# A change to a kernel

A Trainium2 kernel in Tile. Each change is traced through the code before it is run; then its result is given, and at the end why.

## The inputs

From the reference program:

~~~python
D_MODEL = 1024
BATCH = 1
SEQ = 512
DEPTH = 1
CHUNK = 64
LEFT_CHUNKS = 8
BAND = LEFT_CHUNKS + 1
N_HEADS = 16
HEAD_DIM = 64
D_ATTN = N_HEADS * HEAD_DIM
MAX_REL = 128
D_RNN = D_MODEL
N_RG_BLOCKS = 16
RG_BLOCK = D_RNN // N_RG_BLOCKS
CONV_W = 4
RG_C = 8.0
D_FF = ((8 * D_MODEL // 3 + 255) // 256) * 256
IN_COLS = 3 * D_ATTN + 2 * D_RNN + 2 * D_MODEL
EPS = 1e-6
NEG_INF = -1e30
kernel_name = "hybrid_chunked_attn_rglru_gated_block"
_drawn_inputs = setup_inputs
def setup_inputs(seed: int = 0) -> dict:
    key = jax.random.key(seed)
    ks = jax.random.split(key, 20)
    L = DEPTH
    def nrm(k, shape, fan_in):
        return jax.random.normal(k, shape, jnp.float32) * (fan_in ** -0.5)
    x = jax.random.normal(ks[0], (BATCH, SEQ, D_MODEL), jnp.float32)
    norm_mix_g = 1.0 + 0.05 * jax.random.normal(ks[1], (L, D_MODEL), jnp.float32)
    w_in = nrm(ks[2], (L, D_MODEL, IN_COLS), D_MODEL)
    b_merge = 0.01 * jax.random.normal(ks[3], (L, 2 * D_MODEL), jnp.float32)
    rel_table = 0.5 * jax.random.normal(ks[4], (L, N_HEADS, 2 * MAX_REL + 1), jnp.float32)
    w_attn_out = nrm(ks[5], (L, D_ATTN, D_MODEL), D_ATTN)
    conv_w = nrm(ks[6], (L, CONV_W, D_RNN), CONV_W)
    conv_b = 0.01 * jax.random.normal(ks[7], (L, D_RNN), jnp.float32)
    w_rg_r = nrm(ks[8], (L, N_RG_BLOCKS, RG_BLOCK, RG_BLOCK), RG_BLOCK)
    b_rg_r = 0.01 * jax.random.normal(ks[9], (L, D_RNN), jnp.float32)
    w_rg_i = nrm(ks[10], (L, N_RG_BLOCKS, RG_BLOCK, RG_BLOCK), RG_BLOCK)
    b_rg_i = 0.01 * jax.random.normal(ks[11], (L, D_RNN), jnp.float32)
    u = jax.random.uniform(ks[12], (L, D_RNN), jnp.float32, 0.9, 0.999)
    a0 = u ** (1.0 / RG_C)
    rg_lambda = jnp.log(a0) - jnp.log1p(-a0)
    w_rnn_out = nrm(ks[13], (L, D_RNN, D_MODEL), D_RNN)
    w_o = nrm(ks[14], (L, D_MODEL, D_MODEL), D_MODEL)
    norm_ffn_g = 1.0 + 0.05 * jax.random.normal(ks[15], (L, D_MODEL), jnp.float32)
    w_ffn_in = nrm(ks[16], (L, D_MODEL, 2 * D_FF), D_MODEL)
    w_ffn_out = nrm(ks[17], (L, D_FF, D_MODEL), D_FF)
    final_norm_g = 1.0 + 0.05 * jax.random.normal(ks[18], (D_MODEL,), jnp.float32)
    return {"x": x, "norm_mix_g": norm_mix_g, "w_in": w_in, "b_merge": b_merge,
            "rel_table": rel_table, "w_attn_out": w_attn_out, "conv_w": conv_w,
            "conv_b": conv_b, "w_rg_r": w_rg_r, "b_rg_r": b_rg_r, "w_rg_i": w_rg_i,
            "b_rg_i": b_rg_i, "rg_lambda": rg_lambda, "w_rnn_out": w_rnn_out, "w_o": w_o,
            "norm_ffn_g": norm_ffn_g, "w_ffn_in": w_ffn_in, "w_ffn_out": w_ffn_out,
            "final_norm_g": final_norm_g}
def setup_inputs(seed=0):
    import zlib
    import numpy as np
    out = dict(_drawn_inputs(seed))
    spreads = {}
    factors = {'norm_mix_g': 2.9,
     'b_merge': 25.827,
     'conv_b': 3.199,
     'b_rg_r': 38.212,
     'b_rg_i': 34.542,
     'norm_ffn_g': 4.39}
    for name, (base, spread) in spreads.items():
        noise = np.random.default_rng([zlib.crc32(name.encode()), seed]).standard_normal(out[name].shape)
        drawn = base * np.exp(spread * noise) if base else spread * noise
        out[name] = __import__('jax').numpy.asarray(drawn.astype(out[name].dtype))
    for name, factor in factors.items():
        out[name] = (out[name] * factor).astype(out[name].dtype)
    return out
~~~

## The kernel

This version passes the check below.

~~~python
from contextlib import ExitStack
import concourse.bass as bass
import concourse.tile as tile
from concourse import mybir
from concourse._compat import with_exitstack
from concourse.masks import make_identity
F32 = mybir.dt.float32
F32R = mybir.dt.float32r
AF = mybir.ActivationFunctionType
ALU = mybir.AluOpType
PSUM = bass.MemoryType.PSUM
P = 128
D = 1024
S = 512
KT = D // P
NT = S // P
HEADS = 16
HD = 64
DFF = 2816
FT = DFF // P
MAXREL = 128
EPS = 1e-6
NEG = -1e30
GELU_C = 0.7978845608028654
GELU_A = 0.044715
C_Q, C_K, C_V, C_XR, C_GR, C_GA, C_GB = (i * D for i in range(7))
V_CW, V_CB, V_BR, V_BI, V_LAM, V_BM, V_GF = 0, 32, 40, 48, 56, 64, 80
NV = 88
CW = 256
@with_exitstack
def block_kernel(ctx: ExitStack, tc: tile.TileContext, x, norm_mix_g, w_in, b_merge, rel_table,
                 w_attn_out, conv_w, conv_b, w_rg_r, b_rg_r, w_rg_i, b_rg_i, rg_lambda,
                 w_rnn_out, w_o, norm_ffn_g, w_ffn_in, w_ffn_out, final_norm_g, out):
    nc = tc.nc
    pe, dve, act, pool, sp = nc.tensor, nc.vector, nc.scalar, nc.gpsimd, nc.sync
    def pool_of(name, bufs=1, side="left"):
        return tc.tile_pool(name=name, bufs=bufs, side=side, reuse_waits="tile")
    def opened(name, bufs=1, side="left"):
        st = ExitStack()
        return st, st.enter_context(pool_of(name, bufs, side))
    cp = ctx.enter_context(pool_of("cp"))
    wp = ctx.enter_context(pool_of("wp", 2))
    tg_ = ctx.enter_context(pool_of("tg", 2))
    xn_stack, xnp = opened("xnT")
    nm_stack, nm = opened("norm")
    rnn_stack, rnp = opened("rnn", 1, "right")
    qk_stack, qkp = opened("qk", 3, "right")
    rw_stack, rw = opened("rw", 2, "right")
    rw2_stack, rw2 = opened("rw2", 2, "right")
    ps = ctx.enter_context(tc.tile_pool(name="ps", bufs=2, space=PSUM))
    dr = ctx.enter_context(tc.tile_pool(name="dr", bufs=1, space=bass.MemoryType.DRAM))
    def f(ap):
        return ap.bitcast(F32)
    def mm_tile(name, tag="mm"):
        return ps.tile([P, S], F32, tag=tag, bufs=4 if tag == "mm" else 2, name=name)
    def mm3(o, sh, sl, mh, ml, start, stop, parts=False):
        pe.matmul(o, sh, mh, start=start, stop=False, skip_group_check=parts)
        pe.matmul(o, sh, ml, start=False, stop=False, skip_group_check=parts)
        pe.matmul(o, sl, mh, start=False, stop=stop, skip_group_check=parts)
    def split(hi, lo, src):
        act.activation(hi, src, AF.Copy)
        dve.tensor_sub(lo, src, f(hi))
    def split_pair(o, src):
        split(o[:, 0], o[:, 1], src)
    def cols(src, col, width=CW):
        return (src, col, width)
    chunks = []
    index = {}
    strassen = [f"gb{j}" for j in range(2, KT, 2)] + [f"yb{j}" for j in range(0, KT, 2)]
    strassen += [f"f{w}{j}" for j in range(2, FT, 2) for w in "gu"]
    def plan(name, *parts, rows=0, kts=KT):
        index[name] = len(chunks)
        chunks.append((name, parts, rows, kts))
    for j in range(0, KT, 2):
        plan(f"xr{j}", cols(w_in, C_XR + j * P))
        plan(f"gr{j}", cols(w_in, C_GR + j * P))
    def plan_qk(pr):
        plan(f"qk{pr}", cols(w_in, C_Q + pr * P, P), cols(w_in, C_K + pr * P, P))
    def plan_v(gr):
        plan(f"v{gr}", cols(w_in, C_V + gr * CW))
    plan_qk(0)
    for j in range(0, KT, 2):
        plan(f"gb{j}", cols(w_in, C_GB + j * P))
    for j in range(0, KT, 2):
        plan(f"yb{j}", cols(w_rnn_out, j * P))
    plan_v(0)
    for pr in range(1, HEADS // 2):
        plan_qk(pr)
        if pr in (2, 4, 6):
            plan_v(pr // 2)
    for j in range(0, KT, 2):
        plan(f"ga{j}", cols(w_in, C_GA + j * P))
    for j in range(0, KT, 2):
        plan(f"ya{j}", cols(w_attn_out, j * P))
    for cc in range(2):
        plan(f"wo{cc}", cols(w_o, cc * S, S))
    for j in range(0, FT, 2):
        plan(f"fg{j}", cols(w_ffn_in, j * P))
        plan(f"fu{j}", cols(w_ffn_in, DFF + j * P))
    for cc in range(2):
        for k0 in range(0, FT, 4):
            plan(f"fo{cc}_{k0}", cols(w_ffn_out, cc * S, S), rows=k0 * P, kts=min(4, FT - k0))
    made = []
    whole, every = slice(0, CW), slice(0, S)
    raws = {}
    extra = {}
    def load(name, k):
        _, parts, rows, kts = chunks[index[name]]
        wide = sum(width for *_, width in parts)
        n = min(4 * CW // wide, kts - k)
        at = rows + k * P
        pl, bufs = wp, 3
        if name in strassen and name[0] == "f":
            loads[0] += 1
            pl, bufs = (room[0], 1) if loads[0] % 4 == 0 else (wp, 3)
        raw = pl.tile([P, n, wide], F32, tag="raw", bufs=bufs, name=f"raw_{name}_{k}")
        to = 0
        for src, col, width in parts:
            sp.dma_start(out=raw[:, :, to:to + width],
                         in_=src[at:at + n * P, col:col + width].rearrange("(k p) e -> p k e", p=P))
            to += width
        raws[name, k] = raw
    slots, loads = [0], [0]
    barrier = ["gb2"]
    room = [None]
    def weight_sums(name):
        for k in (0, 4):
            if (name, k) not in raws:
                load(name, k)
        r0, r1 = raws.pop((name, 0)), raws.pop((name, 4))
        a11, a21, a12, a22 = r0[:, :, 0:P], r0[:, :, P:CW], r1[:, :, 0:P], r1[:, :, P:CW]
        sc = room[0]
        s21, s34 = (pl.tile([P, 2, 4, P], F32, tag=tag, bufs=1, name=f"{tag}_{name}")
                    for pl, tag in ((tp if name[1] == "b" else sc, "s21"), (sc, "s34")))
        s2, s1, s3, s4 = s21[:, 0], s21[:, 1], s34[:, 0], s34[:, 1]
        dve.tensor_add(s1, a21, a22)
        dve.tensor_sub(s2, s1, a11)
        other = pool if name in ("fg2", "fu2", "fg4") else dve
        other.tensor_sub(s3, a11, a21)
        other.tensor_sub(s4, a12, s2)
        blocks_ = {}
        for group in ((("a11", a11), ("a12", a12)), (("s2", s2), ("s1", s1)), (("s3", s3), ("s4", s4)), (("a22", a22),)):
            pl, tag, bufs = sc, "a22", 1 if name[1] == "b" else 2
            if len(group) == 2:
                slots[0] += 1
                pl, tag, bufs = (sc, "whl", 1) if slots[0] % 5 == 0 else (wp, "whl", 4)
            o = pl.tile([P, len(group), 2, 4, P], F32R, tag=tag, bufs=bufs, name=f"whl_{name}_{group[0][0]}")
            together = group[0][0] in ("s2", "s3") and name != "fg2"
            if together:
                split(o[:, :, 0], o[:, :, 1], (s21 if group[0][0] == "s2" else s34)[:])
            for i, (key, src) in enumerate(group):
                if not together:
                    split(o[:, i, 0], o[:, i, 1], src)
                blocks_[key] = o[:, i]
        return blocks_
    def prefetch(n):
        while len(made) < min(n, len(chunks), index.get(barrier[0], len(chunks))):
            name, parts, rows, kts = chunks[len(made)]
            if name in strassen:
                made.append(weight_sums(name))
                continue
            tiles = []
            wide = sum(width for *_, width in parts)
            step = 4 * CW // wide
            for k in range(0, kts, step):
                n_ = min(step, kts - k)
                if name in extra:
                    hl = extra[name].tile([P, 2, n_, wide], F32R, tag="whl", bufs=4, name=f"whl_{name}_{k}")
                else:
                    hl = wp.tile([P, 2, n_, wide], F32R, tag="whl", bufs=4, name=f"whl_{name}_{k}")
                if (name, k) not in raws:
                    load(name, k)
                raw = raws.pop((name, k))
                if len(made) == 0 and k:
                    act.activation(hl[:, 0], raw[:], AF.Copy)
                    pool.tensor_sub(hl[:, 1], raw[:], f(hl[:, 0]))
                else:
                    split(hl[:, 0], hl[:, 1], raw[:])
                tiles.append(hl)
            made.append(lambda part, k, at, tiles=tiles, step=step: tiles[k // step][:, part, k % step, at])
    def weights(name, ahead=1):
        prefetch(index[name] + 1 + ahead)
        return made[index[name]]
    def project(o, whl, c, xs, lo=0, hi=S):
        n = len(xs)
        for k in range(n):
            at = slice(c * P, (c + 1) * P)
            mm3(o[:, lo:hi], whl(0, k, at), whl(1, k, at),
                xs[k][:, 0, lo:hi], xs[k][:, 1, lo:hi], k == 0, k == n - 1)
    def block_sums(eng, blk, t, done):
        for i, kh, half, less in ((0, 0, 1, (0, 0)), (1, 1, 1, 0), (3, 1, 0, 1), (2, 1, 1, (0, 1))):
            def terms():
                yield eng.tensor_sub, blk(kh, half, 0), None if less in (0, 1) else blk(*less, 0)
                yield eng.tensor_add, None, blk(kh, half, 1)
                if less not in (0, 1):
                    yield eng.tensor_sub, None, blk(*less, 1)
            for op, one, two in terms():
                n = len(one or two)
                for m in range(n):
                    at = slice(4 // n * m, 4 // n * (m + 1))
                    o = t[i][:, at]
                    op(o, f(one[m]) if one else o, f(two[m]) if two else t[less][:, at])
                    yield
            done(i)
            yield
    def right_side(blk_at, sums):
        out = {f"b{kh + 1}{half + 1}": lambda part, k, kh=kh, half=half: blk_at(kh, half, part, k)
               for kh in range(2) for half in range(2)}
        out.update({f"t{i + 1}": lambda part, k, i=i: sums[i][:, part, k] for i in range(4)})
        return out
    def product(o, w, b, start):
        for k in range(4):
            mm3(o, w[:, 0, k], w[:, 1, k], b(0, k), b(1, k), start and k == 0, k == 3, parts=True)
    def block_product(name, i, right, c):
        w = weights(name)
        p = ps.tile([P, 256], F32, tag="mm", bufs=4, name=f"p_{name}")
        q = ps.tile([P, 2, 256], F32, tag="st"[i % 2], bufs=2, name=f"q_{name}")
        a, b = (tg_.tile([P, 2, 256], F32, tag="tg", name=f"keep{n}_{name}") for n in "ab")
        def keep(o, src):
            act.activation(o, src, AF.Copy)
        product(p[:], w["a11"], right["b11"], True)
        keep(a[:, 0], p[:])
        product(q[:, 0], w["a12"], right["b21"], True)
        product(p[:], w["s2"], right["t2"], False)
        keep(a[:, 1], p[:])
        product(q[:, 1], w["s1"], right["t1"], True)
        keep(b[:, 0], q[:, 1])
        product(p[:], w["s3"], right["t3"], False)
        keep(b[:, 1], p[:])
        product(q[:, 1], w["s4"], right["b22"], False)
        dve.tensor_add(c[:, 3], b[:, 0], b[:, 1])
        dve.tensor_add(c[:, 0:2], q[:], a[:])
        product(p[:], w["a22"], right["t4"], False)
        keep(c[:, 2], p[:])
    xt = [nm.tile([P, D], F32, name=f"x{t}") for t in range(NT)]
    for t in range(2):
        sp.dma_start(out=xt[t][:], in_=x[t * P:(t + 1) * P, :])
    idle = tg_.tile([P, S], mybir.dt.bfloat16, tag="tg", name="idle")
    dve.memset(idle[:], 0.0)
    busy = ps.tile([P, S], F32, tag="mm", bufs=4, name="busy")
    for _ in range(16):
        pe.matmul(busy[:], idle[:, 0:P], idle[:], start=True, stop=True)
    gm_r = nm.tile([8, P], F32, name="gm_r")
    act.dma_start(out=gm_r[:], in_=norm_mix_g.rearrange("(t p) -> t p", p=P))
    ident = cp.tile([P, P], F32, name="ident")
    make_identity(nc, ident[:])
    eps_t = cp.tile([P, 1], F32, name="eps_t")
    dve.memset(eps_t[:], EPS)
    warm = cp.tile([P, 1], F32, name="warm")
    act.activation(warm[:], eps_t[:], AF.Sqrt)
    load("xr0", 0)
    load("xr0", 4)
    for t in range(2, NT):
        sp.dma_start(out=xt[t][:], in_=x[t * P:(t + 1) * P, :])
    load("gr0", 0)
    wrg_raw = []
    for name, w in (("r", w_rg_r), ("i", w_rg_i)):
        raw = nm.tile([P, 8, P], F32, name=f"wrg_raw_{name}")
        pool.memset(raw[:], 0.0)
        pairs = w.rearrange("(t two) d e -> two d t e", two=2)
        sp.dma_start(out=raw[0:64, :, 0:64], in_=pairs[0])
        sp.dma_start(out=raw[64:128, :, 64:128], in_=pairs[1])
        wrg_raw.append(raw)
    vr = nm.tile([NV, P], F32, name="vr")
    sp.dma_start(out=vr[V_CW:V_CW + 32, :], in_=conv_w.rearrange("w (t p) -> (w t) p", p=P))
    for at, vec, n in ((V_CB, conv_b, 8), (V_BR, b_rg_r, 8), (V_BI, b_rg_i, 8), (V_LAM, rg_lambda, 8), (V_BM, b_merge, 16),
                       (V_GF, norm_ffn_g, 8)):
        sp.dma_start(out=vr[at:at + n, :], in_=vec.rearrange("(t p) -> t p", p=P))
    tab = nm.tile([HEADS, 2 * MAXREL + 1], F32, name="tab")
    act.dma_start(out=tab[:], in_=rel_table)
    def rstd(ssq, name):
        sd = cp.tile([P, 1], F32, tag="sd", bufs=4, name=f"sd_{name}")
        act.activation(sd[:], ssq, AF.Sqrt, bias=eps_t[:], scale=1.0 / D)
        rs = cp.tile([P, 1], F32, tag="rs", bufs=4, name=f"rs_{name}")
        dve.reciprocal(rs[:], sd[:])
        return rs
    def norm_half(pl, src, ssq, g, dst, half, name, whole_of=None, then=None):
        xs = []
        for i in range(2):
            t = 2 * half + i
            rs = rstd(ssq[t], f"{name}{t}")
            xsc = pl.tile([P, D], F32, tag="xs", bufs=2, name=f"xs_{name}{t}")
            dve.tensor_scalar(xsc[:], src[t][:], rs[:, 0:1], None, ALU.mult)
            xs.append(xsc)
        if then:
            act.activation(warm[:], rs[:], then)
        for jp in range(0, KT, 2):
            pt = ps.tile([P, 2, 256], F32, tag="t", bufs=2, name=f"pt_{name}{half}_{jp}")
            for i in range(2):
                for j in range(2):
                    pe.transpose(pt[:, j, i * P:(i + 1) * P], xs[i][:, (jp + j) * P:(jp + j + 1) * P], ident[:])
            for j in range(2):
                jj = jp + j
                hi, lo = dst(jj, 0, half), dst(jj, 1, half)
                act.activation(hi, pt[:, j], AF.Identity, scale=g[:, jj:jj + 1])
                dve.scalar_tensor_tensor(lo, pt[:, j], g[:, jj:jj + 1], f(hi), ALU.mult, ALU.subtract)
                if whole_of:
                    act.activation(whole_of(jj, half), pt[:, j], AF.Identity, scale=g[:, jj:jj + 1])
    def features(pl, tag, name):
        t = pl.tile([P, KT, 2, S], F32R, tag=tag, name=name)
        return t, [t[:, k] for k in range(KT)]
    ssq = []
    def squares(t):
        junk = nm.tile([P, D], F32, tag="junk", bufs=1, name=f"junk{t}")
        q = cp.tile([P, 1], F32, tag="ssq", bufs=4, name=f"ssq{t}")
        act.activation(junk[:], xt[t][:], AF.Square, accum_out=q[:])
        ssq.append(q[:])
    gm_p = ps.tile([P, S], F32, tag="s", bufs=2, name="gm_p")
    pe.transpose(gm_p[:, 0:8], gm_r[:], ident[0:8, 0:8])
    gm = cp.tile([P, 8], F32, name="gm")
    act.copy(gm[:], gm_p[:, 0:8])
    xn_whole, xnT = features(xnp, "xn", "xnT")
    def xn_at(k, part, half):
        return xnT[k][:, part, half * 256:half * 256 + 256]
    squares(0)
    squares(1)
    norm_half(nm, xt, ssq, gm, xn_at, 0, "mix")
    first = {}
    def first_half(name):
        whl = weights(name, 0)
        for c in range(2):
            first[name, c] = mm_tile(f"po_{name}_{c}")
            project(first[name, c], whl, c, xnT, 0, 256)
    squares(2)
    squares(3)
    first_half("xr0")
    norm_half(nm, xt, ssq, gm, xn_at, 1, "mix")
    first_half("gr0")
    vp = ps.tile([P, S], F32, tag="t", bufs=2, name="vp")
    pe.transpose(vp[:, 0:NV], vr[:], ident[0:NV, 0:NV])
    vc = cp.tile([P, NV], F32, name="vc")
    dve.tensor_copy(vc[:], vp[:, 0:NV])
    hb = cp.tile([P, 32], F32, name="hb")
    dve.tensor_scalar(hb[:, 0:16], vc[:, V_BR:V_BR + 16], 0.5, None, ALU.mult)
    dve.tensor_scalar(hb[:, 16:32], vc[:, V_BM:V_BM + 16], 0.5, None, ALU.mult)
    gf = vc[:, V_GF:V_GF + 8]
    ext = nm.tile([HEADS, 640], F32, tag="junk", bufs=1, name="ext")
    ext_d = dr.tile([HEADS, 640], F32, name="ext_d")
    pool.tensor_copy(ext[:, 0:384], tab[:, 256:257].to_broadcast([HEADS, 384]))
    pool.tensor_copy(ext[:, 384:640], tab[:, 255::-1])
    act.dma_start(out=ext_d[:], in_=ext[:])
    def bias_tile(h):
        b = aw.tile([P, S], F32, tag="bias", bufs=2, name=f"bias{h}")
        src = ext_d[h:h + 1, 0:S]
        band = bass.AP(tensor=src.tensor, offset=src.offset, ap=[[1, P], [1, S]])
        sp.dma_start(out=b[:], in_=band)
        pool.memset(b[64:128, 448:512], NEG)
        return b
    def softplus_neg():
        lam = vc[:, V_LAM:V_LAM + 8]
        al = cp.tile([P, 8], F32, name="sp_al")
        act.activation(al[:], lam, AF.Abs)
        e = cp.tile([P, 8], F32, name="sp_e")
        act.activation(e[:], al[:], AF.Exp, scale=-1.0)
        e2 = cp.tile([P, 8], F32, name="sp_e2")
        dve.tensor_scalar(e2[:], e[:], 2.0, None, ALU.add)
        r = cp.tile([P, 8], F32, name="sp_r")
        dve.reciprocal(r[:], e2[:])
        s = cp.tile([P, 8], F32, name="sp_s")
        dve.tensor_mul(s[:], e[:], r[:])
        s2 = cp.tile([P, 8], F32, name="sp_s2")
        dve.tensor_mul(s2[:], s[:], s[:])
        poly = cp.tile([P, 8], F32, name="sp_p")
        dve.tensor_scalar(poly[:], s2[:], 1.0 / 17, 1.0 / 15, ALU.mult, ALU.add)
        for c in (13, 11, 9, 7, 5, 3):
            dve.tensor_mul(poly[:], poly[:], s2[:])
            dve.tensor_scalar(poly[:], poly[:], 1.0 / c, None, ALU.add)
        dve.tensor_mul(poly[:], poly[:], s2[:])
        dve.tensor_scalar(poly[:], poly[:], 1.0, None, ALU.add)
        dve.tensor_mul(poly[:], poly[:], s[:])
        neg = cp.tile([P, 8], F32, name="sp_n")
        dve.tensor_scalar(neg[:], lam, -1.0, 0.0, ALU.mult, ALU.max)
        dve.scalar_tensor_tensor(neg[:], poly[:], 2.0, neg[:], ALU.mult, ALU.add)
        sp2 = cp.tile([P, 8], F32, name="sp2")
        dve.tensor_scalar(sp2[:], neg[:], 2.0, None, ALU.mult)
        sp4 = cp.tile([P, 8], F32, name="spm4")
        dve.tensor_scalar(sp4[:], neg[:], -4.0, None, ALU.mult)
        return sp2, sp4
    sp2, spm4 = softplus_neg()
    wrg = []
    for name, raw in zip("ri", wrg_raw):
        hl = rw2.tile([P, 2, 8, P], F32R, bufs=1, name=f"wrg_{name}")
        act.activation(hl[:, 0], raw[:], AF.Copy)
        pool.tensor_sub(hl[:, 1], raw[:], f(hl[:, 0]))
        wrg.append(hl)
    nm_stack.close()
    t_stack, tp = opened("sums", 4)
    xn_sums = [None] * 4
    xn_tmp = tp.tile([P, 4, 256], F32, tag="tmp", bufs=1, name="xn_tmp")
    def xn_block(kh, half, part):
        return [xn_whole[:, k:k + 2, part, half * 256:half * 256 + 256] for k in (4 * kh, 4 * kh + 2)]
    def xn_sum(i):
        o = xn_sums[i] = tp.tile([P, 2, 4, 256], F32R, tag="sum", name=f"xn_sum{i}")
        act.activation(o[:, 0], xn_tmp[:], AF.Copy)
        for k in (0, 2):
            pool.tensor_sub(o[:, 1, k:k + 2], xn_tmp[:, k:k + 2], f(o[:, 0, k:k + 2]))
    xn_steps = block_sums(pool, xn_block, [xn_tmp] * 4, xn_sum)
    xn_right = right_side(lambda kh, half, part, k: xn_at(4 * kh + k, part, half), xn_sums)
    u_pairs = []
    def rnn_conv(j, po_xr):
        def tap(w):
            return vc[:, V_CW + 8 * w + j:V_CW + 8 * w + j + 1]
        xc = rw.tile([P, S], F32, tag="xc", name=f"xc{j}")
        act.activation(xc[:], po_xr[:], AF.Identity, bias=vc[:, V_CB + j:V_CB + j + 1], scale=tap(3))
        for d in range(1, 4):
            dve.scalar_tensor_tensor(xc[:, d:S], po_xr[:, 0:S - d], tap(3 - d), xc[:, d:S], ALU.mult, ALU.add)
        xch = rw2.tile([P, 2, S], F32R, tag="xch", name=f"xch{j}")
        act.activation(xch[:, 0], xc[:], AF.Copy)
        pool.tensor_sub(xch[:, 1], xc[:], f(xch[:, 0]))
        return xc, xch
    def rnn_gelu(j, po_gr):
        g = rw.tile([P, S], F32, tag="g", name=f"g{j}")
        act.activation(g[:], po_gr[:], AF.Square, scale=(GELU_C * GELU_A) ** 0.5)
        dve.scalar_tensor_tensor(g[:], g[:], GELU_C, po_gr[:], ALU.add, ALU.mult)
        act.activation(g[:], g[:], AF.Tanh)
        dve.scalar_tensor_tensor(g[:], g[:], 1.0, po_gr[:], ALU.add, ALU.mult)
        return g
    def rnn_gates(j, xc, xch, g):
        gates = []
        for n in range(2):
            po = ps.tile([P, S], F32, tag="s", bufs=2, name=f"rg{j}_{n}")
            mm3(po[:], wrg[n][:, 0, j], wrg[n][:, 1, j], xch[:, 0], xch[:, 1], True, True)
            gt = rw.tile([P, S], F32, tag=f"gt{n}", bufs=(2, 3)[n], name=f"gt{j}_{n}")
            act.activation(gt[:], po[:], AF.Tanh, bias=hb[:, 8 * n + j:8 * n + j + 1], scale=0.5)
            gates.append(gt)
        tr, ti = gates
        if j % 2 == 0:
            u_pairs.append(rw.tile([P, 2, S], F32, tag="u", bufs=2, name=f"u{j}"))
        u = u_pairs[-1][:, j % 2]
        act.activation(u, tr[:], AF.Tanh, bias=sp2[:, j:j + 1], scale=sp2[:, j:j + 1])
        act.activation(tr[:], tr[:], AF.Exp, bias=spm4[:, j:j + 1], scale=spm4[:, j:j + 1])
        dve.scalar_tensor_tensor(u, tr[:], 1.0, u, ALU.add, ALU.mult)
        a = rw.tile([P, S], F32, tag="a", bufs=3, name=f"a{j}")
        pool.tensor_scalar(a[:], u, -1.0, 1.0, ALU.mult, ALU.add)
        dve.scalar_tensor_tensor(u, u, 2.0, u, ALU.subtract, ALU.mult)
        dve.scalar_tensor_tensor(ti[:], ti[:], 1.0, xc[:], ALU.add, ALU.mult)
        return j, u, a, ti, g
    def rnn_scan(j, u, a, ti, g):
        dve.scalar_tensor_tensor(ti[:], ti[:], 0.5, u, ALU.mult, ALU.mult)
        dve.tensor_tensor_scan(u, a[:], ti[:], 0.0, ALU.mult, ALU.add)
        dve.scalar_tensor_tensor(u, u, 0.5, g[:], ALU.mult, ALU.mult)
        if j % 2 == 0:
            rnn_pairs.append(rnp.tile([P, 2, 2, S], F32R, tag="big", bufs=4, name=f"rnn{j}"))
        o = rnn_pairs[-1][:, j % 2]
        act.activation(o[:, 0], u, AF.Copy)
        pool.tensor_sub(o[:, 1], u, f(o[:, 0]))
        return o
    rnn = []
    rnn_pairs = []
    conv, held = [], []
    def gates_of(n):
        while len(conv) > n:
            held.append(rnn_gates(*conv.pop(0)))
        if len(held) == 2:
            act.activation(u_pairs[-1][:], u_pairs[-1][:], AF.Sqrt, scale=-1.0)
            while held:
                rnn.append(rnn_scan(*held.pop(0)))
    for j in range(0, KT, 2):
        convs = []
        for c in range(2):
            wx = weights(f"xr{j}", 2)
            if j == 0:
                po = first["xr0", c]
                project(po, wx, c, xnT, 256, S)
            else:
                po = mm_tile(f"po_xr{j + c}")
                project(po, wx, c, xnT)
            convs.append(rnn_conv(j + c, po))
            if j:
                next(xn_steps, None)
                next(xn_steps, None)
            gates_of(1 - c)
        for c in range(2):
            wg = weights(f"gr{j}", 2 if j < 6 else 1)
            if j == 0:
                po = first["gr0", c]
                project(po, wg, c, xnT, 256, S)
            else:
                po = mm_tile(f"po_gr{j + c}", "t")
                project(po, wg, c, xnT)
            conv.append((j + c, *convs[c], rnn_gelu(j + c, po)))
            if j:
                next(xn_steps, None)
                next(xn_steps, None)
    def blocks(ap):
        return ap.rearrange("p (b i) -> p b i", i=P)
    def backwards(ap):
        return blocks(ap)[:, :, ::-1]
    def halves(e):
        own, other = slice(e * HD, e * HD + HD), slice(HD - e * HD, 2 * HD - e * HD)
        return own, other
    qk = {}
    def qk_pool(pr):
        return aw if pr % 2 else qkp
    def q_tile(pr):
        po = mm_tile(f"po_q{pr}")
        project(po, weights(f"qk{pr}"), 0, xnT)
        q = qk_pool(pr).tile([P, 2, S], F32R, tag="qk", bufs=3, name=f"q{pr}")
        for e in range(2):
            own, other = halves(e)
            src = backwards(po[own, :])
            act.activation(blocks(q[own, e]), src, AF.Copy, scale=0.125)
            dve.scalar_tensor_tensor(blocks(q[other, e]), src, 0.125, blocks(f(q[own, e])), ALU.mult, ALU.subtract)
        qk[pr] = [q]
    def k_tile(pr):
        po = mm_tile(f"po_k{pr}")
        project(po, weights(f"qk{pr}"), 1, xnT)
        kh = qk_pool(pr).tile([P, 2, S], F32R, tag="qk", bufs=3, name=f"kh{pr}")
        kl = qk_pool(pr).tile([P, 2, S], F32R, tag="qk", bufs=3, name=f"kl{pr}")
        for e in range(2):
            own, other = halves(e)
            act.activation(kh[own, e], po[own, :], AF.Copy)
            dve.tensor_sub(kl[own, e], po[own, :], f(kh[own, e]))
            act.activation(kh[other, e], po[own, :], AF.Copy)
            pool.tensor_copy(kl[other, e], kl[own, e])
        qk[pr] += [kh, kl]
    def gb_tile(j, o):
        pb = mm_tile(f"po_gb{j}")
        project(pb, weights(f"gb{j - j % 2}", 0), j % 2, xnT)
        gate_b(j, o, pb[:])
    def gate_b(j, o, src):
        act.activation(o, src, AF.Tanh, bias=hb[:, 24 + j:25 + j], scale=0.5)
    for _ in xn_steps:
        pass
    tb = {0: tp.tile([P, 2, S], F32, tag="tmp", bufs=1, name="tb0")}
    gates_of(1)
    q_tile(0)
    gates_of(0)
    k_tile(0)
    gb_tile(0, tb[0][:, 0])
    gb_tile(1, tb[0][:, 1])
    rw2_stack.close()
    rw_stack.close()
    z_stack, zp = opened("zB", 1, "right")
    gs_stack, gs = opened("gs", 1, "right")
    room[0] = gs
    barrier[0] = "v0"
    prefetch(index["gb2"] + 1)
    def rnn_block(kh, half, part):
        return [o[:, :, part, half * 256:half * 256 + 256] for o in rnn_pairs[2 * kh:2 * kh + 2]]
    rnn_t = [gs.tile([P, 4, 256], F32, name=f"rnn_t{i}") for i in range(4)]
    for _ in block_sums(pool, rnn_block, rnn_t, lambda i: None):
        pass
    zs = [zp.tile([P, 2, S], F32, name=f"zb{j}") for j in range(0, KT, 2)]
    zB = [zs[j // 2][:, j % 2] for j in range(KT)]
    def quarters(t):
        return t[:].rearrange("p a (b c) -> p (a b) c", b=2)
    for j in range(2, KT, 2):
        block_product(f"gb{j}", j // 2, xn_right, quarters(zs[j // 2]))
        for c in range(2):
            gate_b(j + c, zB[j + c], zB[j + c])
        tb[j] = zs[j // 2]
    rnn_sums = []
    for i in range(4):
        rnn_sums.append(tp.tile([P, 2, 4, 256], F32R, tag="sum", name=f"rnn_sum{i}"))
        split(rnn_sums[i][:, 0], rnn_sums[i][:, 1], rnn_t[i][:])
    rnn_right = right_side(lambda kh, half, part, k: rnn[4 * kh + k][:, part, half * 256:half * 256 + 256], rnn_sums)
    for j in range(0, KT, 2):
        y = gs.tile([P, 2, S], F32, tag="y", bufs=1, name=f"yb{j}")
        block_product(f"yb{j}", j // 2, rnn_right, quarters(y))
        dve.scalar_tensor_tensor(zs[j // 2][:], tb[j][:], 1.0, y[:], ALU.add, ALU.mult)
    gs_stack.close()
    t_stack.close()
    barrier[0] = "wo1"
    aw2_stack, aw2 = opened("aw2", 2)
    aw_stack, aw = opened("aw", 2, "right")
    vs = {}
    def v_tile(gr, t):
        wv = weights(f"v{gr}")
        po = mm_tile(f"po_v{gr}_{t}", "mm" if gr else "t")
        for k in range(KT):
            mm3(po[:, 0:256], xnT[k][:, 0, t * P:(t + 1) * P], xnT[k][:, 1, t * P:(t + 1) * P],
                wv(0, k, whole), wv(1, k, whole), k == 0, k == KT - 1)
        v = aw.tile([P, 2, 4, HD], F32R, tag="v", bufs=8, name=f"v{gr}_{t}")
        split(v[:, :, 0::3], v[:, :, 1:3], po[:, 0:256].rearrange("p (a b d) -> p a b d", a=2, b=2))
        vs.setdefault(gr, []).append(v)
    def scores(h):
        pr, e = divmod(h, 2)
        q, kh, kl = qk[pr]
        bias = bias_tile(h)
        lsum = cp.tile([P, NT], F32, tag="lsum", bufs=2, name=f"l{h}")
        nmax = cp.tile([P, NT], F32, tag="nmax", bufs=2, name=f"m{h}")
        rl = cp.tile([P, NT], F32, tag="rl", bufs=2, name=f"rl{h}")
        prob = [aw2.tile([P, (qb + 1) * P], F32, tag=f"p{qb}", name=f"p{h}_{qb}") for qb in range(NT)]
        for qb in range(NT):
            w = (qb + 1) * P
            wm = max(w, 256)
            sc = mm_tile(f"s{h}_{qb}") if qb == 2 else ps.tile([P, S], F32, tag="s", bufs=2, name=f"s{h}_{qb}")
            qs = q[:, e, qb * P:(qb + 1) * P]
            pe.matmul(sc[:, 0:wm], qs, kh[:, e, 0:wm], start=True, stop=False)
            pe.matmul(sc[:, 0:wm], qs, kl[:, e, 0:wm], start=False, stop=True)
            dve.tensor_tensor_reduce(prob[qb][:], sc[:, 0:w], bias[:, S - w:S], -1.0, 3e38, ALU.add, ALU.min, nmax[:, qb:qb + 1])
            act.activation(prob[qb][:], prob[qb][:], AF.Exp, bias=nmax[:, qb:qb + 1], scale=-1.0, accum_out=lsum[:, qb:qb + 1])
        dve.reciprocal(rl[:], lsum[:])
        for qb in range(NT):
            pool.tensor_scalar(prob[qb][:], prob[qb][:], rl[:, qb:qb + 1], 1.0, ALU.mult, ALU.mult)
        return prob
    def transposed(h, prob):
        pp = [aw2.tile([P, 2, S], F32R, tag="pt", bufs=4, name=f"pp{h}_{i}") for i in range(3)]
        pool.memset(f(pp[2][:, :, 256:384]), 0.0)
        for i, kbs in enumerate(((0,), (1,), (2, 3))):
            pt = ps.tile([P, S], F32, tag="t", bufs=2, name=f"pT{h}_{i}")
            for kb in kbs:
                for qb in range(kb, NT):
                    at = qb - min(kb, 2) if kb < 3 else 2
                    pe.transpose(pt[:, at * P:(at + 1) * P], prob[qb][:, kb * P:(kb + 1) * P], ident[:])
            for at, lo, n in (((0, 0, 512),), ((0, 0, 384),), ((0, 0, 256), (384, 256, 128)))[i]:
                split(pp[i][:, 0, at:at + n], pp[i][:, 1, at:at + n], pt[:, lo:lo + n])
        return pp
    aT = []
    aT_pairs = []
    oacc = []
    def weigh(h, pp):
        pr, e = divmod(h, 2)
        own, other = halves(e)
        if e == 0:
            oacc.append(tg_.tile([P, S], F32, tag="tg", name=f"oacc{pr}"))
        acc = oacc[pr]
        po = mm_tile(f"o{h}")
        for kb in range(NT):
            i, lo, n = ((0, 0, 512), (1, 0, 384), (2, 0, 256), (2, 256, 256))[kb]
            st = vs[pr // 2][kb][:, pr % 2, 2 * e:2 * e + 2].rearrange("p a d -> p (a d)")
            for part in range(2):
                pe.matmul(po[:, S - n:S], st, pp[i][:, part, lo:lo + n], start=kb == 0 and part == 0, stop=kb == NT - 1 and part == 1)
        act.activation(acc[own, :], po[other, :], AF.Copy)
        dve.tensor_add(acc[own, :], po[own, :], acc[own, :])
        if e == 1:
            if pr % 2 == 0:
                aT_pairs.append(rnp.tile([P, 2, 2, S], F32R, tag="big", bufs=4, name=f"aT{pr}"))
            o = aT_pairs[-1][:, pr % 2]
            split(blocks(o[:, 0]), blocks(o[:, 1]), backwards(acc[:]))
            aT.append(o)
    ta = []
    def ga_tile(j):
        wa = weights(f"ga{j - j % 2}")
        if j < 4:
            t = aw.tile([P, S], F32, tag="v", bufs=8, name=f"ta{j}")[:]
        elif j % 2 == 0:
            t2 = (aw if j % 4 else qkp).tile([P, 2, S], F32, tag="qk", bufs=3, name=f"ta{j}")
            ta.extend([t2[:, 0], t2[:, 1]])
            t = ta[j]
        else:
            t = ta[j]
        pa = mm_tile(f"po_ga{j}")
        project(pa, wa, j % 2, xnT)
        act.activation(t, pa[:], AF.Tanh, bias=hb[:, 16 + j:17 + j], scale=0.5)
        if j < 4:
            ta.append(t)
    steps = []
    for pr in range(1, HEADS // 2):
        steps.append((1.0, lambda pr=pr: q_tile(pr)))
        steps.append((1.0, lambda pr=pr: k_tile(pr)))
        if pr in (2, 4, 6):
            for t in range(NT):
                steps.append((0.5, lambda pr=pr, t=t: v_tile(pr // 2, t)))
    qkv = sum(s[0] for s in steps)
    for j in range(KT):
        steps.append((1.0, lambda j=j: ga_tile(j)))
    spent = 0.0
    def fill(upto):
        nonlocal spent
        while steps and spent < upto:
            w, what = steps.pop(0)
            what()
            spent += w
    prob = scores(0)
    for t in range(NT):
        v_tile(0, t)
    for h in range(HEADS):
        pp = transposed(h, prob)
        if h + 1 < HEADS:
            prob = scores(h + 1)
        if h < 12:
            fill(min(qkv, qkv * (h + 0.9) / 12))
        else:
            fill(qkv + (1, 3, 5, 8)[h - 12])
        weigh(h, pp)
        if h < 12:
            fill(min(qkv, qkv * (h + 1.3) / 12))
        else:
            fill(qkv + (2, 4, 6, 8)[h - 12])
    aw2_stack.close()
    wo_stack, wop = opened("wo", 4)
    extra["wo1"] = wop
    barrier[0] = "fg2"
    _, mT = features(xnp, "xn", "mT")
    for j in range(KT):
        py = mm_tile(f"po_ya{j}")
        project(py, weights(f"ya{j - j % 2}"), j % 2, aT)
        dve.scalar_tensor_tensor(ta[j], ta[j], 1.0, py[:], ALU.add, ALU.mult)
        dve.tensor_add(ta[j], ta[j], zB[j])
        split_pair(mT[j], ta[j])
    aw_stack.close()
    z_stack.close()
    qk_stack.close()
    rnn_stack.close()
    hp = ctx.enter_context(pool_of("h", 1, "right"))
    hn_stack, hnp = opened("hnT", 1, "right")
    ht = [hp.tile([P, D], F32, name=f"h{t}") for t in range(NT)]
    for t in range(NT):
        act.dma_start(out=ht[t][:], in_=x[t * P:(t + 1) * P, :])
    x32_stack, x32p = opened("x32", 1, "right")
    bl = {(kh, half): (x32p if (kh, half) == (0, 1) else hnp).tile([P, 2, 4, 256], F32R, name=f"hn{kh}{half}")
          for kh in range(2) for half in range(2)}
    x32 = [x32p.tile([P, 2, S], F32, name=f"x32_{i}") for i in range(4)]
    def f_at(k, half):
        return x32[k // 2][:, k % 2, half * 256:half * 256 + 256]
    def hn_at(k, part, half):
        return bl[k // 4, half][:, part, k % 4]
    hsq = []
    prefetch(index["wo1"] + 1)
    for t in range(NT):
        q2 = cp.tile([P, 2], F32, tag="hsq2", bufs=2, name=f"hsq2_{t}")
        for cc in range(2):
            wo = weights(f"wo{cc}", 0)
            po = mm_tile(f"po_h{cc}_{t}")
            for k in range(KT):
                mm3(po[:], mT[k][:, 0, t * P:(t + 1) * P], mT[k][:, 1, t * P:(t + 1) * P],
                    wo(0, k, every), wo(1, k, every), k == 0, k == KT - 1)
            hs = ht[t][:, cc * S:(cc + 1) * S]
            dve.scalar_tensor_tensor(hs, po[:], 0.5, hs, ALU.mult, ALU.add)
            junk = tg_.tile([P, S], F32, tag="tg", name=f"hj{t}_{cc}")
            act.activation(junk[:], hs, AF.Square, accum_out=q2[:, cc:cc + 1])
        q = cp.tile([P, 1], F32, tag="ssq", bufs=4, name=f"hsq{t}")
        dve.tensor_reduce(q[:], q2[:], mybir.AxisListType.X, ALU.add)
        hsq.append(q[:])
        if t == 1:
            norm_half(x32p, ht, hsq, gf, hn_at, 0, "ffn", f_at)
    wo_stack.close()
    xn_stack.close()
    acp = ctx.enter_context(pool_of("act", 13))
    bt_stack, btp = opened("bt")
    act2 = []
    def act_tile(j):
        o = acp.tile([P, 2, S], F32, tag="act", name=f"act{j}")
        act2.append(o)
        return o
    def swiglu_gate(pg, j):
        tg = tg_.tile([P, S], F32, tag="tg", name=f"tf{j}")
        act.activation(tg[:], pg[:], AF.Silu)
        return tg
    def project_half(o, whl, c, half):
        at = slice(c * P, (c + 1) * P)
        for k in range(KT):
            mm3(o[:, half * 256:half * 256 + 256], whl(0, k, at), whl(1, k, at),
                hn_at(k, 0, half), hn_at(k, 1, half), k == 0, k == KT - 1)
    first = [mm_tile(f"po_f{i}") for i in range(4)]
    for i, name in enumerate(("fg0", "fg0")):
        project_half(first[i], weights(name), i % 2, 0)
    norm_half(x32p, ht, hsq, gf, hn_at, 1, "ffn", f_at, AF.Silu)
    for i, name in enumerate(("fu0", "fu0")):
        project_half(first[2 + i], weights(name, 0), i % 2, 0)
    def sums(name):
        t = acp.tile([P, 4, 256], F32, tag="act", name=f"sum_{name}")
        return t
    def of_x(kh, half, i):
        return x32[2 * kh + i][:, :, half * 256:half * 256 + 256]
    def halves_of(dst, op, in0, in1):
        for i in range(2):
            op(dst[:, 2 * i:2 * i + 2], in0(i), in1(i))
    def own_half(t):
        return lambda i: t[:, 2 * i:2 * i + 2]
    t1, t2, t3, t4 = (sums(f"t{i}") for i in range(1, 5))
    halves_of(t1, dve.tensor_sub, lambda i: of_x(0, 1, i), lambda i: of_x(0, 0, i))
    halves_of(t2, dve.tensor_sub, lambda i: of_x(1, 1, i), own_half(t1))
    halves_of(t3, pool.tensor_sub, lambda i: of_x(1, 1, i), lambda i: of_x(0, 1, i))
    halves_of(t4, pool.tensor_sub, lambda i: of_x(1, 0, i), own_half(t2))
    bt = []
    for i, t in enumerate((t1, t2, t3, t4)):
        o = btp.tile([P, 2, 4, 256], F32R, name=f"bt{i}")
        act.activation(o[:, 0], t[:], AF.Copy)
        (pool if i == 3 else dve).tensor_sub(o[:, 1], t[:], f(o[:, 0]))
        bt.append(o)
    hn_right = right_side(lambda kh, half, part, k: bl[kh, half][:, part, k], bt)
    x32_stack.close()
    sc_stack, sc = opened("sc", 2)
    room[0] = sc
    barrier[0] = "fo0_16"
    prefetch(index["fg2"] + 1)
    for i, name in enumerate(("fg0", "fg0", "fu0", "fu0")):
        project_half(first[i], weights(name, 0), i % 2, 1)
    act0 = act_tile(0)
    for c in range(2):
        tg = swiglu_gate(first[c], c)
        dve.tensor_mul(act0[:, c], tg[:], first[2 + c][:])
    actT = {}
    def split_act(i):
        o = act2[i]
        pl, bufs = (acp, 13) if i == 0 else (ohp, 6) if i < 7 else (op, 4)
        hi = pl.tile([P, 2, S], F32R, tag="act", bufs=bufs, name=f"act_hi{i}")
        lo = acp.tile([P, 2, S], F32R, tag="act", bufs=13, name=f"act_lo{i}")
        act.activation(hi[:], o[:], AF.Copy)
        (pool if i in (0, 1, 2, 4) else dve).tensor_sub(lo[:], o[:], f(hi[:]))
        for c in range(2):
            actT[2 * i + c] = (hi[:, c], lo[:, c])
    for j in range(2, FT, 2):
        if j == FT - 2:
            split_act(0)
        g, u = (sc.tile([P, 4, 256], F32, tag=f"c{w}", name=f"c_{w}{j}") for w in "gu")
        block_product(f"fg{j}", 0, hn_right, g)
        o = act_tile(j)[:].rearrange("p a b -> p (a b)")
        act.activation(o, g[:].rearrange("p a b -> p (a b)"), AF.Silu)
        block_product(f"fu{j}", 1, hn_right, u)
        dve.tensor_mul(o, o, u[:].rearrange("p a b -> p (a b)"))
    sc_stack.close()
    bt_stack.close()
    hn_stack.close()
    ohp = ctx.enter_context(pool_of("act_hi", 6, "right"))
    op = ctx.enter_context(pool_of("out", 4, "right"))
    for i, name in enumerate(n for n, *_rest in chunks if n.startswith("fo")):
        if i % 4 >= 2:
            extra[name] = op
    barrier[0] = None
    g_fin = op.tile([P, D], F32, bufs=1, name="g_fin")
    act.dma_start(out=g_fin[:], in_=final_norm_g.partition_broadcast(P))
    osq = [cp.tile([P, 4], F32, name=f"osq{t}") for t in range(NT)]
    def out_tile(t, po, k0, wf, at=every, parts=False):
        for k in range(min(4, FT - k0)):
            kk = k0 + k
            mm3(po[:, at], actT[kk][0][:, t * P:(t + 1) * P], actT[kk][1][:, t * P:(t + 1) * P],
                wf(0, k, at), wf(1, k, at), kk == 0, kk == FT - 1, parts)
    def h_out(cc, t, po, eng, i, at=every):
        n = slice(cc * S + at.start, cc * S + at.stop)
        hs = ht[t][:, n]
        dve.tensor_add(hs, po[:, at], hs)
        junk = op.tile([P, S], F32, tag="junk", bufs=2, name=f"oj{t}_{i}")
        act.activation(junk[:, 0:at.stop - at.start], hs, AF.Square, accum_out=osq[t][:, i:i + 1])
        eng.tensor_mul(hs, hs, g_fin[:, n])
    def out_norm(t, parts):
        part = cp.tile([P, 1], F32, tag="part", bufs=2, name=f"part{t}")
        if parts > 1:
            dve.tensor_reduce(part[:], osq[t][:, 0:parts], mybir.AxisListType.X, ALU.add)
            dve.tensor_scalar(part[:], part[:], 1.0 / D, EPS, ALU.mult, ALU.add)
        else:
            dve.tensor_scalar(part[:], osq[t][:, 0:1], 1.0 / D, EPS, ALU.mult, ALU.add)
        return part
    def h_norm(t, part, i):
        sd = cp.tile([P, 1], F32, tag="sd", bufs=4, name=f"osd{t}")
        act.activation(sd[:], osq[t][:, i:i + 1], AF.Sqrt, bias=part[:], scale=1.0 / D)
        rs = cp.tile([P, 1], F32, tag="rs", bufs=4, name=f"ors{t}")
        dve.reciprocal(rs[:], sd[:])
        act.activation(ht[t][:, 0:384], ht[t][:, 0:384], AF.Copy, scale=rs[:, 0:1])
        dve.tensor_scalar(ht[t][:, 384:], ht[t][:, 384:], rs[:, 0:1], None, ALU.mult)
        sp.dma_start(out=out[t * P:(t + 1) * P, 384:], in_=ht[t][:, 384:])
        act.dma_start(out=out[t * P:(t + 1) * P, 0:384], in_=ht[t][:, 0:384])
    ks = list(range(0, FT, 4))
    late = 4
    for cc in range(2):
        tags = ((("mm", 4),) * 4, (("s", 2), ("s", 2), ("t", 2), ("t", 2)))[cc]
        pos = [ps.tile([P, S], F32, tag=tag, bufs=nb, name=f"po_out{cc}_{t}") for t, (tag, nb) in enumerate(tags)]
        for k0 in ks[:late] if cc else ks:
            if cc == 0:
                for i in range(max(1, k0 // 2), min(k0 + 4, FT) // 2):
                    split_act(i)
            wf = weights(f"fo{cc}_{k0}", 3)
            for t in range(NT):
                out_tile(t, pos[t], k0, wf, parts=cc == 1 and t == NT - 1)
        if cc == 0:
            for t in range(NT):
                h_out(0, t, pos[t], pool, 0)
    wfs = [weights(f"fo1_{k0}", 0) for k0 in ks[late:]]
    for t in range(NT):
        pieces = (every,) if t < NT - 1 else (slice(0, CW), slice(CW, S))
        for i, at in enumerate(pieces):
            for k0, wf in zip(ks[late:], wfs):
                out_tile(t, pos[t], k0, wf, at, len(pieces) > 1)
            part = out_norm(t, i + 1) if i == len(pieces) - 1 else None
            h_out(1, t, pos[t], dve, i + 1, at)
        h_norm(t, part, len(pieces))
_INS = ["x", "norm_mix_g", "w_in", "b_merge", "rel_table", "w_attn_out", "conv_w", "conv_b", "w_rg_r", "b_rg_r",
        "w_rg_i", "b_rg_i", "rg_lambda", "w_rnn_out", "w_o", "norm_ffn_g", "w_ffn_in", "w_ffn_out", "final_norm_g"]
def kernel(**inputs):
    import numpy as _np
    import concourse.bacc as _bacc
    from concourse.bass_utils import run_bass_kernel_spmd as _run
    nc = _bacc.Bacc("TRN2", target_bir_lowering=False, num_devices=1, dynamic_dma_scratch_size=1024)
    arrays, args = {}, []
    for name in _INS:
        a = _np.ascontiguousarray(inputs[name])
        if name != "final_norm_g":
            a = a[0]
        arrays[f"in_{name}_dram"] = a
        args.append(nc.dram_tensor(f"in_{name}_dram", a.shape, mybir.dt.from_np(a.dtype), kind="ExternalInput").ap())
    args.append(nc.dram_tensor("out_0_dram", (S, D), F32, kind="ExternalOutput").ap())
    with tile.TileContext(nc, schedule_with_timeline_sim=True) as tc:
        block_kernel(tc, *args)
    r = _run(nc, [arrays], core_ids=[0])
    return r.results[0]["out_0_dram"].reshape(1, S, D)
~~~

## The check

Each version is built for the chip and then run in the instruction-level simulator with its race detector on. The run must end, and the outputs must be finite and agree with the reference within bounds. A version can fail by a data race, a semaphore race, a deadlock, NaN or inf, wrong values, a read of memory that it has not written, or a refusal by the build. The simulator fills memory that was never written with NaN and refuses most reads of bytes that still belong to an earlier tile. Tile gives a tile its slot at its first write; tiles of one tag take their slots in the order in which the code first writes them, while other ready work may be reordered; a deadlock over slots is found when the kernel is built.

## Change 1, to the kernel above

~~~diff
--- before.py
+++ after.py
@@ -814,15 +814,15 @@
     g_fin = op.tile([P, D], F32, bufs=1, name="g_fin")
     act.dma_start(out=g_fin[:], in_=final_norm_g.partition_broadcast(P))
     osq = [cp.tile([P, 4], F32, name=f"osq{t}") for t in range(NT)]
-    def out_tile(t, po, k0, wf, at=every, parts=False):
+    def out_tile(t, po, k0, wf, at):
         for k in range(min(4, FT - k0)):
             kk = k0 + k
-            mm3(po[:, at], actT[kk][0][:, t * P:(t + 1) * P], actT[kk][1][:, t * P:(t + 1) * P],
-                wf(0, k, at), wf(1, k, at), kk == 0, kk == FT - 1, parts)
-    def h_out(cc, t, po, eng, i, at=every):
+            mm3(po[:, 0:at.stop - at.start], actT[kk][0][:, t * P:(t + 1) * P], actT[kk][1][:, t * P:(t + 1) * P],
+                wf(0, k, at), wf(1, k, at), kk == 0, kk == FT - 1)
+    def h_out(cc, t, po, eng, i, at):
         n = slice(cc * S + at.start, cc * S + at.stop)
         hs = ht[t][:, n]
-        dve.tensor_add(hs, po[:, at], hs)
+        dve.tensor_add(hs, po[:, 0:at.stop - at.start], hs)
         junk = op.tile([P, S], F32, tag="junk", bufs=2, name=f"oj{t}_{i}")
         act.activation(junk[:, 0:at.stop - at.start], hs, AF.Square, accum_out=osq[t][:, i:i + 1])
         eng.tensor_mul(hs, hs, g_fin[:, n])
@@ -845,28 +845,30 @@
         act.dma_start(out=out[t * P:(t + 1) * P, 0:384], in_=ht[t][:, 0:384])
     ks = list(range(0, FT, 4))
     late = 4
-    for cc in range(2):
-        tags = ((("mm", 4),) * 4, (("s", 2), ("s", 2), ("t", 2), ("t", 2)))[cc]
-        pos = [ps.tile([P, S], F32, tag=tag, bufs=nb, name=f"po_out{cc}_{t}") for t, (tag, nb) in enumerate(tags)]
+    for cc, tags in enumerate(("mmmm", "sstmm")):
+        pieces = [(t, every) for t in range(NT)] if cc == 0 else [*((t, every) for t in range(3)), (3, slice(0, CW)), (3, slice(CW, S))]
+        pos = [ps.tile([P, S], F32, tag={"m": "mm"}.get(tag, tag), bufs=4 if tag == "m" else 2, name=f"po_out{cc}_{i}")
+               for i, tag in enumerate(tags)]
         for k0 in ks[:late] if cc else ks:
             if cc == 0:
                 for i in range(max(1, k0 // 2), min(k0 + 4, FT) // 2):
                     split_act(i)
             wf = weights(f"fo{cc}_{k0}", 3)
-            for t in range(NT):
-                out_tile(t, pos[t], k0, wf, parts=cc == 1 and t == NT - 1)
+            for (t, at), po in zip(pieces, pos):
+                out_tile(t, po, k0, wf, at)
         if cc == 0:
-            for t in range(NT):
-                h_out(0, t, pos[t], pool, 0)
+            for (t, at), po in zip(pieces, pos):
+                h_out(0, t, po, pool, 0, at)
     wfs = [weights(f"fo1_{k0}", 0) for k0 in ks[late:]]
-    for t in range(NT):
-        pieces = (every,) if t < NT - 1 else (slice(0, CW), slice(CW, S))
-        for i, at in enumerate(pieces):
-            for k0, wf in zip(ks[late:], wfs):
-                out_tile(t, pos[t], k0, wf, at, len(pieces) > 1)
-            part = out_norm(t, i + 1) if i == len(pieces) - 1 else None
-            h_out(1, t, pos[t], dve, i + 1, at)
-        h_norm(t, part, len(pieces))
+    for i, ((t, at), po) in enumerate(zip(pieces, pos)):
+        for k0, wf in zip(ks[late:], wfs):
+            out_tile(t, po, k0, wf, at)
+        n = max(1, i - 1)
+        if i != 3:
+            part = out_norm(t, n)
+        h_out(1, t, po, dve, n, at)
+        if i != 3:
+            h_norm(t, part, n)
 _INS = ["x", "norm_mix_g", "w_in", "b_merge", "rel_table", "w_attn_out", "conv_w", "conv_b", "w_rg_r", "b_rg_r",
         "w_rg_i", "b_rg_i", "rg_lambda", "w_rnn_out", "w_o", "norm_ffn_g", "w_ffn_in", "w_ffn_out", "final_norm_g"]
 def kernel(**inputs):
~~~

### Trace

1. The hunks in order.
 - `out_tile` loses `parts` and the default of `at`. The PSUM operand becomes `po[:, 0:at.stop - at.start]`, and `mm3` is called with its own default `parts=False`.
 - `h_out` reads PSUM at `po[:, 0:at.stop - at.start]`. Its `hs`, `g_fin` and `junk` indices stay.
 - The `cc` loop takes tags from `"mmmm"` and `"sstmm"`. `cc == 1` now has five PSUM tiles: tags s, s, t, mm, mm. `pieces` becomes a list of `(t, at)` pairs.
 - The last loop runs over five pairs. It has a column index `n = max(1, i - 1)` and skips `out_norm` and `h_norm` at `i == 3`. It touches `osq[t]`, `part`, and `ht`.

2. PSUM space. Tag mm has 4 slots, s has 2 and t has 2, each `[P, S]` F32 = 2048 bytes, one bank. That makes 8 banks, the size the Trainium skill gives in its PSUM page. The dict `{"m": "mm"}.get(tag, tag)` maps m to "mm" with 4 bufs, and s and t keep themselves with 2. No tag gains a slot, so the total stays at 8 banks.

3. Could the two mm tiles of `cc == 1` deadlock? For `cc == 0` the four mm tiles are first written at `k0 = 0`, and read last by `h_out(0, t, po, pool, 0, at)` for t = 0..3. That loop comes before the first write of `pos[3]` and `pos[4]` in `cc == 1`. Those two matmuls wait for the release of two mm slots by `dve.tensor_add(hs, po[...], hs)`. That add needs only `cc == 0` matmuls, which stand earlier on TensorE. `pos[0]` and `pos[1]` take the s slots and `pos[2]` one t slot. Their previous users, among them s in `scores`, `rnn_gates` and `block_product`, t in `norm_half` and the same helper, ended long before. No cycle forms.

4. Accumulation groups. Does dropping `skip_group_check` matter? Piece 3 writes `po[:, 0:256]` of `pos[3]`, and piece 4 writes `po[:, 0:256]` of `pos[4]`. They are distinct tiles, and so distinct banks. In each, `kk == 0` starts once at `k0 = 0`, and `kk == FT - 1 = 21` stops once at `k0 = 20`, k = 1. No second start falls into either bank in between, so the zero-region rule is kept. Every matmul of a group covers the same columns.

5. Shapes and indices. For piece 4, `at = slice(256, 512)`: the output is 256 columns and `wf(0, k, at)` selects columns 256..511 of the 512-wide weight tile, also 256. In `h_out` with cc = 1, `n = slice(768, 1024)`, `hs` is 256 wide and the PSUM source is 0:256. The junk slice is 0:256. For `every`, 0:512 is used throughout. `at` is passed in every call: the two in the `cc` loop and the two in the last loop. The values land in the right columns of `ht[3]`.

6. Weight tiles. `weights(f"fo{cc}_{k0}", 3)` is called for k0 = 0, 4, 8, 12 in `cc == 1`, and `wfs` takes 16 and 20 with ahead 0. The order of requests equals the old one. All pieces for a given k0 are issued before the next k0 is asked for, so slot release order of `whl` is kept.

7. Now the column index, run by hand in the last loop. The `osq[t]` tiles are `[P, 4]`. The `cc == 0` loop writes column 0 of each through `h_out(0, t, po, pool, 0, at)`.
 - i = 0, t = 0: n = max(1, -1) = 1. `out_norm(0, 1)` takes the else branch and reads column 0. `h_out` writes column 1. `h_norm(0, part, 1)` reads column 1.
 - i = 1, t = 1: n = max(1, 0) = 1. Same pattern.
 - i = 2, t = 2: n = max(1, 1) = 1. Same pattern.
 - i = 3, t = 3: n = max(1, 2) = 2. `out_norm` is skipped. `h_out(1, 3, po, dve, 2, at)` writes column 2 of `osq[3]`.
 - i = 4, t = 3: n = max(1, 3) = 3. `out_norm(3, 3)` has parts 3 > 1 and runs `dve.tensor_reduce(part[:], osq[t][:, 0:parts], ...)` over columns 0, 1 and 2.
 Who writes column 1 of `osq[3]`? Only an `h_out` with t = 3 and index 1 could, and none exists: t = 3 gets index 0, then 2, then 3. The old loop used indices 0, 1, 2 for t = 3 with `out_norm(3, 2)` over 0:2, so the sequence has moved up by one and left a hole.

8. What do those bytes hold? `osq` is allocated in `cp`, opened first and kept to the end by `ctx.enter_context`, with a distinct name per t. No other tile is shown to share the slot, and nothing sets the tile to zero: there is no memset of `osq`. The accumulator output writes only the `[:, i:i + 1]` column. The bytes at column 1 have therefore never been written, and the simulator holds NaN there. The Vector reduce reads them on every schedule, since the read does not depend on timing. If the NaN were let through, `part`, then `sd`, `rs` and the rows 384..511 of the output would be NaN.

9. Remaining places. `h_norm(3, part, 3)` reads column 3, written by the i = 4 `h_out`. `part` is made before that `h_out`, so in the i = 4 trip it survives in its own slot (tag part, bufs 2). `ht[3]` columns 0:512 are scaled by `g_fin` in the `cc == 0` pass and 512:1024 in two pieces before `h_norm`. No unordered pair shows, since all of these are tile accesses tracked by the framework.

10. Weighing. The PSUM change, the tags, the widths and the weight order all close. The one fault is `osq[3][:, 1:2]`, read by the reduce in `out_norm(3, 3)` with no writer anywhere. It is certain. Its first manifestation is the read of never-written memory itself, with NaN in the last 128 rows as its consequence. The forecast is a failure by an unwritten read, with a NaN report as the nearest other name for the same event.

Verdict before the run: it reads memory that it has not written, or goes out of bounds (chance of passing: 2 in 100).

### Result

The version read memory that it had not written, or went out of bounds.

~~~text
RuntimeError: Attempt to read data for sbuf tensor osq3_8139 (id: 870) accessed memory that's partially uninitialized
~~~

## Trying a fix

Steps 7 and 8 found it: `osq3_8139` is `osq[3]`, partially uninitialized at column 1 when `out_norm(3, 3)` reduces it. The repair must number the two pieces of t = 3 as 1 and 2; `n = max(1, i - 1)` alone sets that index.

~~~diff
--- before.py
+++ after.py
@@ -864,5 +864,5 @@
         for k0, wf in zip(ks[late:], wfs):
             out_tile(t, po, k0, wf, at)
-        n = max(1, i - 1)
+        n = max(1, i - 2)
         if i != 3:
             part = out_norm(t, n)
~~~

The indices become 1, 1, 1, 1, 2. For t = 3 columns 0 and 1 are written before `out_norm(3, 2)` reduces them, and `h_norm(3, part, 2)` reads column 2, written by the last `h_out`. For t = 0 to 2 nothing changes. No tile, slot or PSUM bank is added. The remaining risk is a fault behind the stopped read, in the last stores or the accumulation in separate banks; both look closed. Chance of passing: 96 in 100.

The patched version passed the check.

The run confirms that the reduce and `h_norm` read written columns, and that the five PSUM tiles pass the build and the simulator; it was not run on a chip. The patch cures the fault: all three partial sums for t = 3 count exactly once. It adds no order and gives up nothing of the change. The code shows no other place to mend.

## Why change 1 failed

The check's rule decides: a Vector reduce may not read memory that was never written, on any schedule. Before the change, `enumerate(pieces)` restarted for each t, so `i + 1` numbered the late columns from 1, and `out_norm(t, i + 1)` covered exactly the columns written so far.

By the code, a chip would add whatever column 1 held to the sum of squares and scale output rows 384 to 511 wrongly unless that value happened to be negligible (not run).

The trace in hindsight. The forecast was right, and steps 7 and 8 decided it. One sentence of step 6 is too broad: `wfs` asks for k0 = 16 and k0 = 20 together before any late piece is issued, and the last loop then runs both for each piece in turn, so it is not true there that all pieces of one k0 are issued before the next is asked for. The old code did the same, so the verdict does not depend on it. The patched version keeps the five PSUM tiles and their tags, the widths and the default group check, so the doubts of steps 3 to 6 are settled for the build and the simulator. The NaN in rows 384 to 511 was conditional and was not seen, since the read itself stopped the run.

To carry over. When a flattened loop derives an accumulator column from its counter, list the columns written for each row tile and compare them with the range that the later reduce reads.
